# A change to a kernel

A Trainium2 kernel in Tile. Each change is traced through the code before it is run; then its result is given, and at the end why.

## The inputs

From the reference program:

~~~python
D_MODEL = 1024
BATCH = 1
SEQ = 1024
DEPTH = 1
RET_HEADS = 4
RET_DK = 128
RET_DV = 256
RET_CHUNK = 128
SWA_HEADS = 8
SWA_KV_HEADS = 2
SWA_DH = 64
WINDOW = 128
D_FF = 4 * D_MODEL
EPS = 1e-6
RET_QK = RET_HEADS * RET_DK
RET_V = RET_HEADS * RET_DV
SWA_Q = SWA_HEADS * SWA_DH
SWA_KV = SWA_KV_HEADS * SWA_DH
IN_SPLITS = (RET_QK, RET_QK, RET_V, RET_V, SWA_Q, SWA_KV, SWA_KV, D_MODEL, D_MODEL)
D_IN = sum(IN_SPLITS)
SPLIT_IDX = tuple(int(i) for i in np.cumsum(IN_SPLITS)[:-1])
MIX_WIDTH = D_MODEL
POOL_WIDTH = MIX_WIDTH // 2
POOL_WINDOWS = (2, 4, 8, 16)
N_POOL_GROUPS = len(POOL_WINDOWS)
POOL_GROUP_WIDTH = POOL_WIDTH // N_POOL_GROUPS
ATTN_WIDTH = MIX_WIDTH - POOL_WIDTH
HEAD_DIM = 64
N_HEADS = ATTN_WIDTH // HEAD_DIM
IN_WIDTH = POOL_WIDTH + 3 * ATTN_WIDTH + N_HEADS
D_FF_2 = 4 * D_MODEL
BLOCK_Q = 128
LN_EPS = 1e-5
NEG_INF = -1e30
ALPHA = float((2.0 * DEPTH) ** 0.25)
BETA = float((8.0 * DEPTH) ** -0.25)
_drawn_inputs = setup_inputs
def setup_inputs(seed=0):
    out = dict(first_inputs(seed))
    for name, value in second_inputs(seed + 1).items():
        if name != "x":
            out[name + "_2"] = value
    return out
def setup_inputs(seed=0):
    import zlib
    import numpy as np
    out = dict(_drawn_inputs(seed))
    spreads = {}
    factors = {'post_mix_norm': 3.557,
     'pre_mlp_norm': 4.133,
     'post_mlp_norm': 4.521,
     'b_f_2': 4.328,
     'pool_scale_2': 3.191,
     'ln2_b_2': 2.667}
    for name, (base, spread) in spreads.items():
        noise = np.random.default_rng([zlib.crc32(name.encode()), seed]).standard_normal(out[name].shape)
        drawn = base * np.exp(spread * noise) if base else spread * noise
        out[name] = __import__('jax').numpy.asarray(drawn.astype(out[name].dtype))
    for name, factor in factors.items():
        out[name] = (out[name] * factor).astype(out[name].dtype)
    return out
~~~

## The kernel

This version passes the check below. Parts that the changes do not touch are left out, as marked.

~~~python
from contextlib import ExitStack
import numpy as np
import concourse.bass as bass
import concourse.tile as tile
from concourse import mybir
from concourse._compat import with_exitstack
F32 = mybir.dt.float32
R32 = mybir.dt.float32r
BF16 = mybir.dt.bfloat16
AF = mybir.ActivationFunctionType
ALU = mybir.AluOpType
T = 1024
D = 1024
EPS = 1e-6
LN_EPS = 1e-5
ALPHA = float(2.0 ** 0.25)
RET_H = 4
SWA_H = 8
ATT_H = 8
DH = 64
BIG = 3.0e38
class Act:
    def __init__(self, pool, nk, tag, name):
        self.pool, self.nk, self.tag, self.name = pool, nk, tag, name
        self.t = {}
    def tile(self, part, th, kp):
        key = (part, th, kp)
        if key not in self.t:
            self.t[key] = self.pool.tile(
                [128, 2, 512], R32, tag=self.tag, name=f"{self.name}{part}{th}{kp}")
        return self.t[key]
    def rhs(self, part, k, th):
        return self.tile(part, th, k // 2)[:, k % 2, :]
    def lhs(self, part, k, t):
        return self.tile(part, t // 4, k // 2)[:, k % 2, (t % 4) * 128:(t % 4 + 1) * 128]
@with_exitstack
def body(ctx, tc, I, out, cfg):
    nc = tc.nc
    pool = lambda name, **kw: ctx.enter_context(tc.tile_pool(name=name, **kw))
    cp = pool("const", bufs=1)
    sp = pool("sb", bufs=1)
    pp = pool("ps", bufs=1, space=bass.MemoryType.PSUM)
    dp = pool("dr", bufs=1, space=bass.MemoryType.DRAM)
    B = cfg
    def big(tag, dt=F32, name="big", shape=(128, 1024)):
        return sp.tile(list(shape), dt, tag=tag, name=name, bufs=B[tag])
    def half(tag="e", dt=F32, name="half", shape=(128, 512)):
        return sp.tile(list(shape), dt, tag=tag, name=name, bufs=B[tag])
    def small(w=8, name="small"):
        return sp.tile([128, w], F32, tag="s", name=name, bufs=B["s"])
    def psum(tag, shape=(128, 512)):
        return pp.tile(list(shape), F32, tag=tag, name="ps_" + tag, bufs=B["ps" + tag])
    act = nc.scalar.activation
    tt = nc.vector.tensor_tensor
    stt = nc.vector.scalar_tensor_tensor
    ptt = nc.gpsimd.tensor_tensor
    dma = nc.sync.dma_start
    def copy(out, in_, scale=1.0):
        act(out, in_, AF.Copy, scale=scale)
    def load(src, n=1024, name="raw", tag="raw"):
        t = sp.tile([128, 1040 if tag == "raw" else 1024], F32, tag=tag, name=name, bufs=B[tag])
        dma(out=t[:, :n], in_=src)
        return t
    def split(dst_h, dst_l, src):
        copy(dst_h, src)
        tt(dst_l, src, dst_h.bitcast(F32), ALU.subtract)
    def weights(src, n=1024, tag="w"):
        raw = load(src, n)
        wd = 1040 if tag == "w" else 1024
        h = sp.tile([128, wd], R32, tag=tag, name="wh", bufs=B[tag])
        l = sp.tile([128, wd], R32, tag=tag, name="wl", bufs=B[tag])
        split(h[:, :n], l[:, :n], raw[:, :n])
        return h, l
    PASSES = ((0, 0), (0, 1), (1, 0))
    def mm3_steps(ps, terms):
        n = 3 * len(terms)
        i = 0
        for L, R in terms:
            for a, b in PASSES:
                nc.tensor.matmul(ps, lhsT=L[a], rhs=R[b], start=i == 0, stop=i == n - 1)
                i += 1
            yield 3
    def run(steps):
        for _ in steps:
            pass
    def mm3(ps, terms):
        run(mm3_steps(ps, terms))
    def half_steps(w, a, th, nk, off, evict):
        ps = psum("m")
        yield from mm3_steps(ps, [([p[:, off + k * 128:off + (k + 1) * 128] for p in w],
                                   [a.rhs(0, k, th), a.rhs(1, k, th)]) for k in range(nk)])
        evict(th, ps)
    def unit_half(*args):
        run(half_steps(*args))
    def a_steps(src, a, evict, nk=8):
        w = weights(src, nk * 128)
        for th in range(2):
            yield from half_steps(w, a, th, nk, 0, evict)
    def unit_a(*args):
        run(a_steps(*args))
    def b_steps(srcs, a, evict, n):
        ws = [weights(s, 4 * n) for s in srcs]
        for t in range(8):
            ps = psum("m")
            yield from mm3_steps(ps[:, :n], [([a.lhs(0, k, t), a.lhs(1, k, t)],
                                              [p[:, (k % 4) * n:(k % 4 + 1) * n] for p in ws[k // 4]])
                                             for k in range(8)])
            evict(t, ps)
    def unit_b(*args):
        run(b_steps(*args))
    class Filler:
        def __init__(self):
            self.q = []
            self.credit = 0.0
        def add(self, *steps):
            self.q.extend(steps)
        def __call__(self, n):
            self.credit += n
            while self.credit > 0 and self.q:
                try:
                    self.credit -= next(self.q[0])
                except StopIteration:
                    self.q.pop(0)
            if not self.q:
                self.credit = 0.0
        def finish(self, steps):
            while any(s is steps for s in self.q):
                self(3)
        def drain(self):
            while self.q:
                self(3)
    fill = Filler()
    def rsqrt(dst, src):
        ptt(dst, src, mhalf[:, 0:1].to_broadcast(list(dst.shape)), ALU.pow)
    ident = cp.tile([128, 128], F32, name="ident")
    upper = cp.tile([128, 128], F32, name="upper")
    vec = cp.tile([128, 128], F32, name="vec")
    junk = cp.tile([128, 512], BF16, name="junk")
    dma(out=vec, in_=I["vec"])
    NV = {}
    o = 0
    for nm, w in VEC:
        NV[nm] = vec[:, o:o + w]
        o += w
    mhalf = NV["mhalf"]
    hT = Act(sp, 8, "a", "hT")
    hT.pool = type("P", (), {"tile": lambda self, s, d, tag, name: sp.tile(s, d, tag=tag, name=name, bufs=B[tag])})()
    APOOL = hT.pool
    def new_act(nk, name):
        return Act(APOOL, nk, "a", name)
    ssq = [big("a", name="ssq", shape=(128, 2, 512)) for _ in range(2)]
    def load_xT(th):
        for kp in range(4):
            raw = load(I["xT"][th, kp], name="xTraw", tag="a")
            h, l = hT.tile(0, th, kp), hT.tile(1, th, kp)
            for j in range(2):
                k = 2 * kp + j
                g = NV["g_pre"][:, k:k + 1]
                s = raw[:, j * 512:(j + 1) * 512]
                copy(h[:, j, :], s, scale=g)
                stt(l[:, j, :], s, g, h[:, j, :].bitcast(F32), ALU.mult, ALU.subtract)
            S = ssq[th].rearrange("p j t -> p (j t)")
            if kp == 0:
                act(S, raw, AF.Square)
            else:
                act(raw, raw, AF.Square)
                ptt(S, S, raw, ALU.add)
    r = cp.tile([128, 8], F32, name="r")
    Rbc = big("gain", name="Rbc")
    def sumsq(dst, src_halves):
        for i, s in enumerate(src_halves):
            act(junk, s, AF.Square, accum_out=dst[:, i:i + 1])
    def load_r():
        ones = half("e", name="ones", shape=(128, 128))
        nc.vector.memset(ones, 1.0)
        for th in range(2):
            S = ssq[th]
            tt(S[:, 0, :], S[:, 0, :], S[:, 1, :], ALU.add)
            ps = psum("x")
            for j in range(4):
                nc.tensor.matmul(ps[:, j:j + 1], lhsT=S[:, 0, j * 128:(j + 1) * 128], rhs=ones[:, 0:1],
                                 start=True, stop=True)
            rt = r[:, 4 * th:4 * th + 4]
            nc.vector.tensor_scalar(rt, ps[:, 0:4], 1.0 / D, EPS, ALU.mult, ALU.add)
            rsqrt(rt, rt)
            ps = psum("x")
            for j in range(4):
                dg = half("h", name="dg", shape=(128, 128))
                nc.vector.tensor_scalar(dg, ident, r[:, 4 * th + j:4 * th + j + 1], None, ALU.mult)
                nc.tensor.matmul(ps[:, j * 128:(j + 1) * 128], lhsT=ones, rhs=dg, start=True, stop=True)
            copy(Rbc[:, th * 512:(th + 1) * 512], ps)
    def ths(th):
        return slice(th * 512, (th + 1) * 512)
    def stack_q(dst):
        def ev(th, ps, scaled=True):
            q = half("e", name="q32")
            H = half("e", R32, name="qH")
            L = half("e", R32, name="qL")
            if scaled:
                tt(q, ps, Rbc[:, ths(th)], ALU.mult)
            else:
                copy(q, ps)
            split(H, L, q)
            for i in range(2):
                s = slice(i * 64, (i + 1) * 64)
                dma(out=dst[i][0:64, ths(th)].bitcast(F32), in_=H[s].bitcast(F32))
                dma(out=dst[i][64:128, ths(th)].bitcast(F32), in_=L[s].bitcast(F32))
        return ev
    def stack_k(dst_h, dst_l):
        def ev(th, ps, scaled=True):
            q = half("e", name="k32")
            H = half("e", R32, name="kH")
            L = half("e", R32, name="kL")
            if scaled:
                tt(q, ps, Rbc[:, ths(th)], ALU.mult)
            else:
                copy(q, ps)
            split(H, L, q)
            for i in range(2):
                s = slice(i * 64, (i + 1) * 64)
                for o in (0, 64):
                    dma(out=dst_h[i][o:o + 64, ths(th)].bitcast(F32), in_=H[s].bitcast(F32))
                    dma(out=dst_l[i][o:o + 64, ths(th)].bitcast(F32), in_=L[s].bitcast(F32))
        return ev
    swa_d = [[dp.tile([256, T], F32, name=f"swa{p}{g}") for g in range(2)] for p in range(2)]
    def store_heads(dst, o2, cols):
        for p in range(2):
            dma(out=dst[p][:, cols].rearrange("(h d) i -> d h i", d=64), in_=o2[p * 64:(p + 1) * 64])
    def swa_scores(g, n, bias, qs, kh, kl):
        W = 256 if n else 128
# ... lines 231 to 257 left out
    def swa_values(g, n, VV, p, j0, nb):
        pts = []
        for b in range(nb):
# ... lines 261 to 263 left out
            H = half("pt", R32, name="PTh")
            L = half("pt", R32, name="PTl")
# ... lines 266 to 268 left out
        o2 = psum("x")
        for b, (H, L) in enumerate(pts):
# ... lines 271 to 273 left out
        os = half("pt", name="os", shape=(128, 4, 128))
        copy(os.rearrange("p r i -> p (r i)"), o2)
        store_heads([swa_d[p][g] for p in range(2)], os, slice(n * 128, (n + 1) * 128))
    nsink = cp.tile([128, 8], F32, name="nsink")
    zr_d = [dp.tile([128, T], F32, name=f"zr{m}") for m in range(8)]
    zs_d = [dp.tile([128, T], F32, name=f"zs{m}") for m in range(8)]
    ms_d = [dp.tile([128, T], F32, name=f"ms{m}") for m in range(8)]
    def gate(src, m, dst):
        def ev(th, ps):
            z = half("e", name="z")
            tt(z, ps, Rbc[:, ths(th)], ALU.mult)
            dma(out=dst[m][:, ths(th)], in_=z)
        return a_steps(src, hT, ev)
    def act_from_dram(a, k, summands, tag="e"):
        for th in range(2):
            ts = []
            for tiles in summands:
                t = half(tag, name="rel")
                o = 0
                for x in tiles:
                    n = x.shape[0]
                    dma(out=t[o:o + n, :], in_=x[:, ths(th)])
                    o += n
                ts.append(t)
            if len(ts) == 2:
                tt(ts[0], ts[0], ts[1], ALU.add)
            split(a.rhs(0, k, th), a.rhs(1, k, th), ts[0])
    def head_qk(h):
        qT = big("t", name="qT")
        kT = big("t", name="kT")
        for i, dst in enumerate((qT, kT)):
            unit_a(wA[14 + 2 * h + i], hT,
                   lambda th, ps: tt(dst[:, ths(th)], ps, Rbc[:, ths(th)], ALU.mult))
        return qT, kT
    def head_vg(h):
        v = [big("t", name="v", shape=(128, 4, 256)) for _ in range(2)]
        sg = [big("t", name="sg", shape=(128, 4, 256)) for _ in range(2)]
        def ev_v(t, ps):
            copy(v[t // 4][:, t % 4, :], ps[:, :256], scale=r[:, t:t + 1])
        def ev_g(t, ps):
            s = half("h", name="sig", shape=(128, 256))
            act(s, ps[:, :256], AF.Sigmoid, scale=r[:, t:t + 1])
            stt(sg[t // 4][:, t % 4, :], ps[:, :256], r[:, t:t + 1], s, ALU.mult, ALU.mult)
        unit_b(I["w_in_b"][2 * h], hT, ev_v, 256)
        unit_b(I["w_in_b"][2 * h + 1], hT, ev_g, 256)
        return v, sg
    load_xT(0)
    dma(out=ident, in_=I["ident"])
    dma(out=upper, in_=I["upper"])
    nc.vector.tensor_scalar(nsink, NV["sinks"], -1.0, None, ALU.mult)
    wA = I["w_in_a"]
    kh = [big("a", R32, "kh") for _ in range(2)]
    kl = [big("a", R32, "kl") for _ in range(2)]
    VVs = [big("a", R32, "VV", (128, 8, 128)) for _ in range(2)]
    ev_k = stack_k(kh, kl)
    wk = weights(wA[0])
    wv = weights(wA[1])
    load_xT(1)
    load_r()
    def ev_v(th, ps):
        v = half("e", name="v32")
        tt(v, ps, Rbc[:, ths(th)], ALU.mult)
        pt = psum("x", (128, 4, 128))
        for j in range(4):
            nc.tensor.transpose(pt[:, j, :], v[:, j * 128:(j + 1) * 128], ident)
        for g in range(2):
            V = VVs[g][:, 4 * th:4 * th + 4, :]
            split(V[:, :, 0:64], V[:, :, 64:128], pt[:, :, g * 64:(g + 1) * 64])
    for th in range(2):
        unit_half(wk, hT, th, 8, 0, ev_k)
        unit_half(wv, hT, th, 8, 0, ev_v)
    def q_units(g):
        qs = [big("a", R32, "qs") for _ in range(4)]
        for j in range(2):
            unit_a(wA[2 + 2 * g + j], hT, stack_q(qs[2 * j:2 * j + 2]))
        return qs
    def q_steps(g, qs):
        for j in range(2):
            yield from a_steps(wA[2 + 2 * g + j], hT, stack_q(qs[2 * j:2 * j + 2]))
    def new_qs():
        return [big("a", R32, "qs") for _ in range(4)]
    qs = [new_qs(), None]
    run(q_steps(0, qs[0]))
    def swa_bias(g):
        bias = big("gain", name="bias")
        dma(out=bias, in_=I["swa_bias"][g])
        return bias
    items = [(g, n) for g in range(2) for n in range(8)]
    bias = [swa_bias(0), None]
    state = {}
    def scores(i):
        if i >= len(items):
            return
        g, n = items[i]
        if bias[g] is None:
            bias[g] = swa_bias(g)
        state[i] = swa_scores(g, n, bias[g], qs[g], kh[g], kl[g])
    scores(0)
    qs[1] = new_qs()
# ... lines 373 to 377 left out
    def load_swa(g):
        for k in range(2):
            act_from_dram(swaT, 2 * g + k, [[swa_d[p][g][k * 128:(k + 1) * 128, :]] for p in range(2)])
# ... lines 381 to 392 left out
    for m in range(8):
# ... lines 394 to 396 left out
        act(z[:, :1024], z[:, :1024], AF.Sigmoid)
        def ev(th, ps):
            y = half("e", name="ys")
            tt(y, ps, z[:, ths(th)], ALU.mult)
            dma(out=ms_d[m][:, ths(th)], in_=y)
        for th in range(2):
# ... lines 403 to 405 left out
    def retention(h, qT, kT, v, sg):
# ... lines 407 to 424 left out
        def finish(n):
            pt = psum("x")[:, :256]
            for j in range(2):
                nc.tensor.transpose(pt[:, j * 128:(j + 1) * 128], ys[n][:, j * 128:(j + 1) * 128], ident)
            H, L = (retT.tile(p, n // 4, h)[:, :, (n % 4) * 128:(n % 4 + 1) * 128] for p in range(2))
            split(H, L, pt.rearrange("p (k i) -> p k i", k=2))
# ... lines 431 to 464 left out
        qk = head_qk(h) if h else qk0
# ... lines 466 to 470 left out
    for m in range(8):
        z = load(zr_d[m], name="zr", tag="t")
        act(z[:, :1024], z[:, :1024], AF.Sigmoid)
        ys = load(ms_d[m], name="ysl", tag="t")
        def ev(th, ps):
            y = half("e", name="yr")
            tt(y, ps, z[:, ths(th)], ALU.mult)
            ptt(y, y, ys[:, ths(th)], ALU.add)
            split(mT.rhs(0, m, th), mT.rhs(1, m, th), y)
        unit_a(I["w_ret_out"][m], retT, ev)
    def out_rows(wsrc):
        return [weights(wsrc[k * 128:(k + 1) * 128, :], tag="t" if k < 3 else "a") for k in range(8)]
    def natural(a, ws, t, ks):
        res = []
        for hf in range(2):
            ps = psum("m")
            mm3(ps, [([a.lhs(0, k, t), a.lhs(1, k, t)], [p[:, ths(hf)] for p in w])
                     for k, w in zip(ks, ws)])
            res.append(ps)
        return res
    def mean_rsqrt(ssq, eps):
        m = small()
        tt(m[:, 0:1], ssq[:, 0:1], ssq[:, 1:2], ALU.add)
        nc.vector.tensor_scalar(m[:, 1:2], m[:, 0:1], 1.0 / D, eps, ALU.mult, ALU.add)
        rsqrt(m[:, 2:3], m[:, 1:2])
        return m[:, 2:3]
    def to_act(a, t, halves_of):
        th, o = t // 4, (t % 4) * 128
        for kp in range(4):
            pt = psum("x", (128, 2, 256))
            for kk in range(2):
                for j in range(2):
# ... lines 503 to 505 left out
            split(a.tile(0, th, kp)[:, :, o:o + 256], a.tile(1, th, kp)[:, :, o:o + 256], pt)
    def gain(name):
        t = big("gain", name=name)
        dma(out=t, in_=I[name].partition_broadcast(128))
        return t
    x1_d = [dp.tile([128, D], F32, name=f"x1{t}") for t in range(8)]
    x2_d = [dp.tile([128, D], F32, name=f"x2{t}") for t in range(8)]
    ws = out_rows(I["w_out"])
# ... lines 514 to 517 left out
        ps = natural(mT, ws, t, range(8))
# ... lines 519 to 525 left out
        for hf in range(2):
# ... lines 527 to 532 left out
        for hf in range(2):
# ... lines 534 to 536 left out
    def mlp(a, w_up, w_dn, first, final, late=lambda t: None):
        acc = [None] * 8
        for g in range(8):
            uT = new_act(4, "uT")
            def ev_of(k):
                def ev(th, ps):
                    rl = half("e", name="relu")
                    act(rl, ps, AF.Relu)
                    H, L = uT.rhs(0, k, th), uT.rhs(1, k, th)
                    act(H, rl, AF.Square)
                    ptt(rl, rl, rl, ALU.mult)
                    tt(L, rl, H.bitcast(F32), ALU.subtract)
                return ev
            if g == 0:
                wu = [weights(w_up[k]) for k in range(3)]
                for th in range(2):
                    for k in range(3):
                        unit_half(wu[k], a, th, 8, 0, ev_of(k))
                unit_a(w_up[3], a, ev_of(3))
            else:
                for k in range(4):
                    unit_a(w_up[4 * g + k], a, ev_of(k))
            ws = [weights(w_dn[(4 * g + k) * 128:(4 * g + k + 1) * 128, :], tag="t" if k < 3 else "w") for k in range(4)]
            for t in range(8):
                ps = natural(uT, ws, t, range(4))
                if g == 7:
                    late(t)
                if g == 0:
                    acc[t] = first(t, ps)
                else:
                    for hf in range(2):
                        tt(acc[t][:, ths(hf)], ps[hf], acc[t][:, ths(hf)], ALU.add)
                if g == 7:
                    final(t, acc[t])
    def first1(t, ps):
        acc = big("a", name="acc")
        for hf in range(2):
            copy(acc[:, ths(hf)], ps[hf])
        return acc
    x2T = new_act(8, "x2T")
    pend = []
    def final1(t, acc):
        if t == 0:
            pend.append(gain("post_mlp_norm"))
# ... lines 581 to 587 left out
        dma(out=x2_d[t], in_=acc)
# ... lines 589 to 591 left out
    def late1(t):
        if t in (3, 5, 7):
            to_act(x2T, t - 3, pend[t - 2:t])
    mlp(h2T, I["w_up"], I["w_down"], first1, final1, late1)
    VV = [[big("a", R32, "VV2", (128, 2, 4, 128)) for _ in range(4)] for _ in range(2)]
    F = cp.tile([128, 8, 8], F32, name="F")
    def unit_v(b):
        def ev(t, ps):
            V = VV[b][t // 2][:, t % 2]
            split(V[:, :, 0:64], V[:, :, 64:128], ps[:, 0:256].rearrange("p (h d) -> p h d", h=4))
            tt(F[:, t, 4 * b:4 * b + 4], ps[:, 256:260], NV["b_f"][:, 4 * b:4 * b + 4], ALU.add)
        return b_steps(I["w_in2_b"][b], x2T, ev, 260)
    crow_d = dp.tile([64, 128], F32, name="crow")
    def decay_sums():
        ap = half("h", name="lsa", shape=(128, 4, 64))
        bp = half("h", name="lsb", shape=(128, 4, 64))
        y, mn, s, z = (ap[:, i, :] for i in range(4))
        q, pre = bp[:, 0, :], bp[:, 1, :]
        f = F.rearrange("p t h -> p (t h)")
        stt(y, f, -1.0, f, ALU.mult, ALU.max)
        act(y, y, AF.Exp, scale=-1.0)
        nc.vector.tensor_scalar(mn, f, 0.0, None, ALU.min)
        nc.vector.tensor_scalar(q, y, 2.0, None, ALU.add)
        nc.vector.reciprocal(q, q)
        tt(s, y, q, ALU.mult)
        tt(z, s, s, ALU.mult)
        nc.vector.tensor_scalar(q, z, 1.0 / 15, None, ALU.mult)
        for d in (13, 11, 9, 7, 5, 3):
            stt(q, q, 1.0 / d, z, ALU.add, ALU.mult)
        stt(q, q, 1.0, s, ALU.add, ALU.mult)
        stt(mn, q, -2.0, mn, ALU.mult, ALU.add)
        nc.vector.memset(pre[:, 0:8], 0.0)
        for t in range(1, 8):
            tt(pre[:, 8 * t:8 * t + 8], pre[:, 8 * t - 8:8 * t], mn[:, 8 * t - 8:8 * t], ALU.add)
        ones = half("e", name="ones2", shape=(128, 128))
        nc.vector.memset(ones, 1.0)
        ps = psum("x")
        nc.tensor.matmul(ps[:, :64], lhsT=upper, rhs=mn, start=True, stop=False)
        nc.tensor.matmul(ps[:, :64], lhsT=ones, rhs=pre, start=False, stop=True)
        copy(y, ps[:, :64], scale=-8.0)
        ps2 = psum("x")
        nc.tensor.transpose(ps2[:64, :128], y, ident)
        row = half("h", name="crow_sb", shape=(128, 128))
        copy(row[:64, :], ps2[:64, :128])
        dma(out=crow_d, in_=row[:64, :])
    wA2 = I["w_in2_a"]
    def qk_steps(m, qs, kh, kl):
        eq, ek = stack_q(qs), stack_k(kh, kl)
        yield from a_steps(wA2[2 * m], x2T, lambda th, ps: eq(th, ps, False))
        yield from a_steps(wA2[2 * m + 1], x2T, lambda th, ps: ek(th, ps, False))
    pool_d = [dp.tile([128, T], F32, name=f"pool{g}") for g in range(4)]
    att_d = [[dp.tile([64, T], F32, name=f"att{p}{h}") for h in range(8)] for p in range(2)]
    def pool_unit(g):
        raw = load(I["pool_w"][g], 128)
        pw = half("h", R32, name="poolw", shape=(128, 2, 128))
        split(pw[:, 0, :], pw[:, 1, :], raw[:, :128])
        u = big("t", name="u")
        unit_a(wA2[8 + g], x2T, lambda th, ps: copy(u[:, ths(th)], ps))
        win = 2 << g
        src = u
        for i in range(g + 1):
            st = 1 << i
            dst = big("t", name="win")
            ptt(dst[:, st:], src[:, st:], src[:, :T - st], ALU.add)
            nc.gpsimd.tensor_copy(dst[:, :st], src[:, :st])
            src = dst
        tt(src[:, :16], src[:, :16], NV["pool_fix"][:, 16 * g:16 * g + 16], ALU.mult)
        stt(src, src, 1.0 / win, u, ALU.mult, ALU.subtract)
        return src, pw
    def pool_mix(g, src, pw):
        for th in range(2):
            H = half("e", R32, name="dh")
            L = half("e", R32, name="dl")
            split(H, L, src[:, ths(th)])
            ps = psum("m")
            mm3(ps, [([pw[:, i, :] for i in range(2)], [H, L])])
            o = half("e", name="po")
            copy(o, ps, scale=NV["pool_scale"][:, g:g + 1])
            dma(out=pool_d[g][:, ths(th)], in_=o)
    def att_bias(h):
        cb = big("gain", name="cb", shape=(128, 8, 128))
        dma(out=cb, in_=crow_d.rearrange("(t h) j -> h t j", h=8)[h].partition_broadcast(128))
        return cb.rearrange("p t j -> p (t j)")
    def att_scores(a, cb, q, kh, kl):
        ps_ = []
        st = small(16, "st2")
        for ii in range(2):
            i = 2 * a + ii
            W = (i + 1) * 128
            p = big("t", name="p2")
            qi = q[:, i * 128:(i + 1) * 128]
            prev = BIG
            for c0 in range(0, W, 512):
                cw = min(512, W - c0)
                s = psum("x")
                diag = c0 + cw == W
                nc.tensor.matmul(s[:, :cw], lhsT=qi, rhs=kh[:, c0:c0 + cw], start=True, stop=False)
                nc.tensor.matmul(s[:, :cw], lhsT=qi, rhs=kl[:, c0:c0 + cw], start=False, stop=not diag)
                if diag:
                    nc.tensor.matmul(s[:, cw - 128:cw], lhsT=identr, rhs=maskr, start=False, stop=True)
                nm = st[:, 4 * ii + c0 // 512:4 * ii + c0 // 512 + 1]
                nc.vector.tensor_tensor_reduce(
                    out=p[:, c0:c0 + cw], in0=s[:, :cw], in1=cb[:, c0:c0 + cw], scale=-0.125,
                    scalar=prev, op0=ALU.add, op1=ALU.min, accum_out=nm)
                prev = nm
            act(p[:, :W], p[:, :W], AF.Exp, bias=prev, scale=-1.0, accum_out=st[:, 8 + ii:9 + ii])
            ps_.append(p)
        nc.vector.reciprocal(st[:, 10:12], st[:, 8:10])
        for ii in range(2):
            W = (2 * a + ii + 1) * 128
            nc.vector.tensor_scalar(ps_[ii][:, :W], ps_[ii][:, :W], st[:, 10 + ii:11 + ii], None, ALU.mult)
        return ps_
    def att_values(h, a, ps_):
        o2 = psum("x")
        def pv(jp, n, H, L):
            for jj in range(2):
                j = 2 * jp + jj
                v = VV[h // 4][j // 2][:, j % 2, h % 4, :]
                oc = o2[:, 0:256] if (jp < a or jj == 0) else o2[:, 128:256]
                pc = slice(jj * 256, min(jj * 256 + 256, n))
                for P_ in (H, L):
                    nc.tensor.matmul(oc, lhsT=v, rhs=P_[:, pc], start=j == 0 and P_ is H,
                                     stop=j == 2 * a + 1 and P_ is L)
        pend = None
        for jp in range(a + 1):
            blocks = [(0, 0), (0, 1), (1, 0), (1, 1)] if jp < a else [(0, 0), (0, 1), (1, 1)]
            pt = psum("x")
            for s_, (jj, ii) in enumerate(blocks):
                j = 2 * jp + jj
                nc.tensor.transpose(pt[:, s_ * 128:(s_ + 1) * 128], ps_[ii][:, j * 128:(j + 1) * 128], ident)
            n = len(blocks) * 128
            H = half("pt", R32, name="PTh2")
            L = half("pt", R32, name="PTl2")
            split(H[:, :n], L[:, :n], pt[:, :n])
            fill(FB[h // 2])
            if pend:
                pv(*pend)
            pend = (jp, n, H, L)
        fill(FA[h // 2])
        pv(*pend)
        os = half("pt", name="os2", shape=(128, 1, 256))
        copy(os[:, 0, :], o2[:, :256])
        store_heads([att_d[p][h] for p in range(2)], os, slice(a * 256, (a + 1) * 256))
    identr = cp.tile([128, 128], R32, name="identr")
    copy(identr, ident)
    maskr = cp.tile([128, 128], R32, name="maskr")
    raw = load(I["causal"], 128)
    copy(maskr, raw[:, :128])
    def new_qk():
        return tuple([big("a", R32, nm) for _ in range(2)] for nm in ("qs2", "kh2", "kl2"))
    run(unit_v(0))
    u0 = pool_unit(0)
    u3 = pool_unit(3)
    run(unit_v(1))
    decay_sums()
    pool_mix(0, *u0)
    u2 = pool_unit(2)
    pool_mix(3, *u3)
    u1 = pool_unit(1)
    pool_mix(2, *u2)
    qk = [new_qk()]
    run(qk_steps(0, *qk[0]))
    pool_mix(1, *u1)
    catT = new_act(8, "catT")
    part = []
    rows2 = {}
    def out_row(wsrc, k, tag):
        return weights(wsrc[k * 128:(k + 1) * 128, :], tag=tag)
    def part_steps():
        for k in range(NP):
            act_from_dram(catT, k, [[pool_d[k]]])
        ws = [out_row(I["w_out_2"], k, "w") for k in range(NP)]
        for t in range(8):
            xr = load(x2_d[t], name="x2r")
            part.append(big("a", name="part"))
            for hf in range(2):
                ps = psum("m")
                yield from mm3_steps(ps, [([catT.lhs(0, k, t), catT.lhs(1, k, t)],
                                           [p[:, ths(hf)] for p in ws[k]]) for k in range(NP)])
                stt(part[t][:, ths(hf)], xr[:, ths(hf)], ALPHA, ps, ALU.mult, ALU.add)
    def att_load(k):
        act_from_dram(catT, 4 + k, [att_d[p][2 * k:2 * k + 2] for p in range(2)])
    items = [(m, i, a) for m in range(4) for i in range(2) for a in AORD]
    state = {}
    cbs = {}
    def scores(n):
        if n >= len(items):
            return
        m, i, a = items[n]
        h = 2 * m + i
        if h not in cbs:
            cbs[h] = att_bias(h)
        qs, kh, kl = qk[m]
        state[n] = att_scores(a, cbs[h], qs[i], kh[i], kl[i])
    scores(0)
    scores(1)
    for n, (m, i, a) in enumerate(items):
        if n % 8 == 0:
            if m < 3:
                qk.append(new_qk())
                nxt = qk_steps(m + 1, *qk[m + 1])
                fill.add(nxt)
            if m == 3:
                fill.add(part_steps())
                att_load(0)
                att_load(1)
        if n == 27:
            att_load(2)
        fill(FA[m])
        if n % 8 == 6:
            fill.finish(nxt)
        scores(n + 2)
        fill(FA[m])
        att_values(2 * m + i, a, state.pop(n))
    att_load(3)
    fill.drain()
    def layer_norm(zs, g, b, full=None):
        st = small(16, "lst")
        for hf in range(2):
            nc.vector.bn_stats(st[:, 6 * hf:6 * hf + 6], zs[hf])
        mv = small(8, "lmv")
        nc.vector.bn_aggr(mv[:, 0:2], st[:, 0:12].rearrange("p (c s) -> p c s", s=6))
        nc.vector.tensor_scalar(mv[:, 2:3], mv[:, 1:2], LN_EPS, None, ALU.add)
        rsqrt(mv[:, 3:4], mv[:, 2:3])
        for hf in range(2):
            z = zs[hf]
            nc.vector.tensor_scalar(z, z, mv[:, 0:1], mv[:, 3:4], ALU.subtract, ALU.mult)
            ptt(z, z, g[:, ths(hf)], ALU.mult)
            ptt(z, z, b[:, ths(hf)], ALU.add)
    for k in range(NP, 4):
        act_from_dram(catT, k, [[pool_d[k]]])
    ws = [out_row(I["w_out_2"], k, "t" if 4 <= k < 7 else "a") for k in range(NP, 8)]
    lg, lb = gain("ln1_g_2"), gain("ln1_b_2")
    x3T = new_act(8, "x3T")
    accs = []
    prev = []
    for t in range(8):
        ps = natural(catT, ws, t, range(NP, 8))
        if t in (3, 5, 7):
            to_act(x3T, t - 3, prev[t - 3:t - 1])
        zs = [half("e" if t % 2 else "pt", name="z1") for _ in range(2)]
        for hf in range(2):
            tt(zs[hf], ps[hf], part[t][:, ths(hf)], ALU.add)
        layer_norm(zs, lg, lb)
        x3 = dp.tile([128, D], F32, name=f"x3{t}")
        for hf in range(2):
            dma(out=x3[:, ths(hf)], in_=zs[hf])
        accs.append(x3)
        prev.append(zs)
    to_act(x3T, 6, prev[6:8])
    def first2(t, ps):
        acc = big("a", name="acc2")
        xr = load(accs[t], name="x3r")
        for hf in range(2):
            stt(acc[:, ths(hf)], xr[:, ths(hf)], ALPHA, ps[hf], ALU.mult, ALU.add)
        return acc
    gb = []
    def final2(t, acc):
        if t == 0:
            gb.append(gain("ln2_g_2"))
            gb.append(gain("ln2_b_2"))
        layer_norm([acc[:, ths(0)], acc[:, ths(1)]], *gb)
        dma(out=out[t * 128:(t + 1) * 128, :], in_=acc)
    mlp(x3T, I["w_mlp1"], I["w_mlp2"], first2, final2)
AORD = (3, 2, 1, 0)
NP = 3
FA = (2.6, 2.6, 2.6, 3.2)
FB = FA
SA, SB, SC = 8, 6, 8
RP, RC = 12, 4.5
VEC = [("g_pre", 8), ("sinks", 8), ("b_f", 8), ("pool_scale", 4), ("ret_w", 4), ("ret_kd", 4),
       ("ret_eps", 4), ("mhalf", 1), ("pool_fix", 64)]
CFG = {"a": 32, "t": 7, "e": 4, "pt": 4, "h": 4, "raw": 2, "w": 6, "gain": 2, "s": 20, "psm": 4, "psx": 4}
def _pack_a(w):
    K, N = w.shape
    return np.ascontiguousarray(
        w.reshape(K // 128, 128, N // 128, 128).transpose(2, 1, 0, 3).reshape(N // 128, 128, K))
def _pack_b(w):
    n = w.shape[1]
    return w.reshape(2, 4, 128, n).transpose(0, 2, 1, 3).reshape(2, 128, 4 * n)
def _constants():
# ... lines 873 to 876 left out
    c = {}
    c["ret_w"] = gam[None, :] ** (-p[:, None] - 1) * dk
    c["ret_kd"] = gam[None, :] ** (127 - p[:, None]) * dk
    c["ret_eps"] = EPS * gam[None, :] ** (-2 * (p[:, None] + 1))
# ... lines 881 to 895 left out
def host_arrays(inp):
    c = _constants()
    x = inp["x"][0]
    A = {}
# ... lines 900 to 942 left out
    for n, wd in VEC:
        vec[:, o:o + wd] = v[n] if n in v else c[n]
        o += wd
    A["vec"] = vec
    for n in ("swa_bias", "upper", "causal", "ident"):
        A[n] = c[n]
    return {n: np.ascontiguousarray(a) for n, a in A.items()}
def program(arrays, cfg=CFG):
    import concourse.bacc as bacc
    nc = bacc.Bacc("TRN2", target_bir_lowering=False, num_devices=1, dynamic_dma_scratch_size=1024)
    I = {n: nc.dram_tensor(f"in_{n}_dram", a.shape, F32, kind="ExternalInput").ap() for n, a in arrays.items()}
    out = nc.dram_tensor("out_0_dram", (T, D), F32, kind="ExternalOutput").ap()
    with tile.TileContext(nc) as tc:
        body(tc, I, out, cfg)
    return nc
def kernel(**inputs):
    from concourse.bass_utils import run_bass_kernel_spmd
    arrays = host_arrays(inputs)
    nc = program(arrays)
    r = run_bass_kernel_spmd(nc, [{f"in_{n}_dram": a for n, a in arrays.items()}], core_ids=[0])
    return r.results[0]["out_0_dram"].reshape(1, T, D)
~~~

## The check

Each version is built for the chip and then run in the instruction-level simulator with its race detector on. The run must end, and the outputs must be finite and agree with the reference within bounds. A version can fail by a data race, a semaphore race, a deadlock, NaN or inf, wrong values, a read of memory that it has not written, or a refusal by the build. The simulator fills memory that was never written with NaN and refuses most reads of bytes that still belong to an earlier tile. Tile gives a tile its slot at its first write; tiles of one tag take their slots in the order in which the code first writes them, while other ready work may be reordered; a deadlock over slots is found when the kernel is built. The race detector takes semaphore waits and drains, with what follows from them, as order. Queue order serves between TensorE's matmuls and transposes, except in the row-tile case below; on another engine it does not order a compute instruction's write after an earlier compute instruction's read, whatever the distance. It also counts as data races, when nothing orders them, two engines on one PSUM bank and 32-partition quadrant, reads included; two matmuls from different row tiles of one tiling mode into one bank and quadrant; and two Pool instructions in which different Q7 cores both read or both write the same 16 partitions, the cores being counted from each operand's start partition. A wait on an engine's compute instruction covers its earlier compute instructions. Most reads of SBUF or PSUM bytes last written under another tensor's name are refused, padding included.

## Change 1, to the kernel above

~~~diff
--- before.py
+++ after.py
@@ -64,12 +64,15 @@
     def split(dst_h, dst_l, src):
         copy(dst_h, src)
         tt(dst_l, src, dst_h.bitcast(F32), ALU.subtract)
-    def weights(src, n=1024, tag="w"):
-        raw = load(src, n)
+    def weights(src, n=1024, tag="w", cuts=1):
+        raw = sp.tile([128, 1040], F32, tag="raw", name="raw", bufs=B["raw"])
         wd = 1040 if tag == "w" else 1024
         h = sp.tile([128, wd], R32, tag=tag, name="wh", bufs=B[tag])
         l = sp.tile([128, wd], R32, tag=tag, name="wl", bufs=B[tag])
-        split(h[:, :n], l[:, :n], raw[:, :n])
+        for i in range(cuts):
+            c = slice(i * n // cuts, (i + 1) * n // cuts)
+            dma(out=raw[:, c], in_=src[:, c])
+            split(h[:, c], l[:, c], raw[:, c])
         return h, l
     PASSES = ((0, 0), (0, 1), (1, 0))
     def mm3_steps(ps, terms):
@@ -130,12 +133,13 @@
             while self.q:
                 self(3)
     fill = Filler()
+    def manual():
+        return tc.manual_schedule(engines={mybir.EngineType.PE}) if cfg.get("man", 0) else ExitStack()
     def rsqrt(dst, src):
         ptt(dst, src, mhalf[:, 0:1].to_broadcast(list(dst.shape)), ALU.pow)
     ident = cp.tile([128, 128], F32, name="ident")
     upper = cp.tile([128, 128], F32, name="upper")
     vec = cp.tile([128, 128], F32, name="vec")
-    junk = cp.tile([128, 512], BF16, name="junk")
     dma(out=vec, in_=I["vec"])
     NV = {}
     o = 0
@@ -143,32 +147,43 @@
         NV[nm] = vec[:, o:o + w]
         o += w
     mhalf = NV["mhalf"]
+    warm = cp.tile([128, 1], F32, name="warm")
+    nc.vector.memset(warm, 0.0)
+    copy(warm, warm)
     hT = Act(sp, 8, "a", "hT")
     hT.pool = type("P", (), {"tile": lambda self, s, d, tag, name: sp.tile(s, d, tag=tag, name=name, bufs=B[tag])})()
     APOOL = hT.pool
     def new_act(nk, name):
         return Act(APOOL, nk, "a", name)
     ssq = [big("a", name="ssq", shape=(128, 2, 512)) for _ in range(2)]
-    def load_xT(th):
-        for kp in range(4):
-            raw = load(I["xT"][th, kp], name="xTraw", tag="a")
-            h, l = hT.tile(0, th, kp), hT.tile(1, th, kp)
-            for j in range(2):
-                k = 2 * kp + j
-                g = NV["g_pre"][:, k:k + 1]
-                s = raw[:, j * 512:(j + 1) * 512]
-                copy(h[:, j, :], s, scale=g)
-                stt(l[:, j, :], s, g, h[:, j, :].bitcast(F32), ALU.mult, ALU.subtract)
-            S = ssq[th].rearrange("p j t -> p (j t)")
-            if kp == 0:
-                act(S, raw, AF.Square)
-            else:
-                act(raw, raw, AF.Square)
-                ptt(S, S, raw, ALU.add)
+    xraw = {}
+    def load_xT(th, kp, cut=False):
+        raw = sp.tile([128, 1024], F32, tag="t", name="xTraw", bufs=B["t"])
+        xraw[th, kp] = raw
+        if not cut:
+            dma(out=raw, in_=I["xT"][th, kp])
+        h, l = hT.tile(0, th, kp), hT.tile(1, th, kp)
+        for j in range(2):
+            k = 2 * kp + j
+            g = NV["g_pre"][:, k:k + 1]
+            s = raw[:, j * 512:(j + 1) * 512]
+            if cut:
+                dma(out=s, in_=I["xT"][th, kp][:, j * 512:(j + 1) * 512])
+            copy(h[:, j, :], s, scale=g)
+            stt(l[:, j, :], s, g, h[:, j, :].bitcast(F32), ALU.mult, ALU.subtract)
+    def square(th, kp):
+        S = ssq[th].rearrange("p j t -> p (j t)")
+        raw = xraw[th, kp]
+        if kp == 0:
+            act(S, raw, AF.Square)
+        else:
+            act(raw, raw, AF.Square)
+            ptt(S, S, raw, ALU.add)
     r = cp.tile([128, 8], F32, name="r")
     Rbc = big("gain", name="Rbc")
     def sumsq(dst, src_halves):
         for i, s in enumerate(src_halves):
+            junk = half("h", BF16, name="junk")
             act(junk, s, AF.Square, accum_out=dst[:, i:i + 1])
     def load_r():
         ones = half("e", name="ones", shape=(128, 128))
@@ -317,18 +332,26 @@
         unit_b(I["w_in_b"][2 * h], hT, ev_v, 256)
         unit_b(I["w_in_b"][2 * h + 1], hT, ev_g, 256)
         return v, sg
-    load_xT(0)
-    dma(out=ident, in_=I["ident"])
-    dma(out=upper, in_=I["upper"])
+    wA = I["w_in_a"]
+    with tc.manual_schedule(engines={mybir.EngineType.SP}):
+        wk = weights(wA[0], cuts=2)
+        load_xT(0, 0, True)
+        wv = weights(wA[1], cuts=2)
+        load_xT(0, 1)
+        dma(out=ident, in_=I["ident"])
+        load_xT(0, 2)
+        load_xT(0, 3)
+        dma(out=upper, in_=I["upper"])
+        for kp in range(4):
+            load_xT(1, kp)
+    for th in range(2):
+        for kp in range(4):
+            square(th, kp)
     nc.vector.tensor_scalar(nsink, NV["sinks"], -1.0, None, ALU.mult)
-    wA = I["w_in_a"]
     kh = [big("a", R32, "kh") for _ in range(2)]
     kl = [big("a", R32, "kl") for _ in range(2)]
     VVs = [big("a", R32, "VV", (128, 8, 128)) for _ in range(2)]
     ev_k = stack_k(kh, kl)
-    wk = weights(wA[0])
-    wv = weights(wA[1])
-    load_xT(1)
     load_r()
     def ev_v(th, ps):
         v = half("e", name="v32")
@@ -483,7 +506,7 @@
     def natural(a, ws, t, ks):
         res = []
         for hf in range(2):
-            ps = psum("m")
+            ps = psum(NT[hf])
             mm3(ps, [([a.lhs(0, k, t), a.lhs(1, k, t)], [p[:, ths(hf)] for p in w])
                      for k, w in zip(ks, ws)])
             res.append(ps)
@@ -635,18 +658,21 @@
         copy(row[:64, :], ps2[:64, :128])
         dma(out=crow_d, in_=row[:64, :])
     wA2 = I["w_in2_a"]
-    def qk_steps(m, qs, kh, kl):
-        eq, ek = stack_q(qs), stack_k(kh, kl)
-        yield from a_steps(wA2[2 * m], x2T, lambda th, ps: eq(th, ps, False))
-        yield from a_steps(wA2[2 * m + 1], x2T, lambda th, ps: ek(th, ps, False))
+    def q_unit(m, qs, kh, kl):
+        ev = stack_q(qs)
+        return a_steps(wA2[2 * m], x2T, lambda th, ps: ev(th, ps, False))
+    def k_unit(m, qs, kh, kl):
+        ev = stack_k(kh, kl)
+        return a_steps(wA2[2 * m + 1], x2T, lambda th, ps: ev(th, ps, False))
     pool_d = [dp.tile([128, T], F32, name=f"pool{g}") for g in range(4)]
     att_d = [[dp.tile([64, T], F32, name=f"att{p}{h}") for h in range(8)] for p in range(2)]
-    def pool_unit(g):
+    pooled = {}
+    def pool_steps(g):
         raw = load(I["pool_w"][g], 128)
         pw = half("h", R32, name="poolw", shape=(128, 2, 128))
         split(pw[:, 0, :], pw[:, 1, :], raw[:, :128])
         u = big("t", name="u")
-        unit_a(wA2[8 + g], x2T, lambda th, ps: copy(u[:, ths(th)], ps))
+        yield from a_steps(wA2[8 + g], x2T, lambda th, ps: copy(u[:, ths(th)], ps))
         win = 2 << g
         src = u
         for i in range(g + 1):
@@ -657,14 +683,15 @@
             src = dst
         tt(src[:, :16], src[:, :16], NV["pool_fix"][:, 16 * g:16 * g + 16], ALU.mult)
         stt(src, src, 1.0 / win, u, ALU.mult, ALU.subtract)
-        return src, pw
-    def pool_mix(g, src, pw):
+        pooled[g] = src, pw
+    def mix_steps(g):
+        src, pw = pooled.pop(g)
         for th in range(2):
             H = half("e", R32, name="dh")
             L = half("e", R32, name="dl")
             split(H, L, src[:, ths(th)])
             ps = psum("m")
-            mm3(ps, [([pw[:, i, :] for i in range(2)], [H, L])])
+            yield from mm3_steps(ps, [([pw[:, i, :] for i in range(2)], [H, L])])
             o = half("e", name="po")
             copy(o, ps, scale=NV["pool_scale"][:, g:g + 1])
             dma(out=pool_d[g][:, ths(th)], in_=o)
@@ -672,8 +699,7 @@
         cb = big("gain", name="cb", shape=(128, 8, 128))
         dma(out=cb, in_=crow_d.rearrange("(t h) j -> h t j", h=8)[h].partition_broadcast(128))
         return cb.rearrange("p t j -> p (t j)")
-    def att_scores(a, cb, q, kh, kl):
-        ps_ = []
+    def att_scores(a, cb, q, kh, kl, ps_):
         st = small(16, "st2")
         for ii in range(2):
             i = 2 * a + ii
@@ -694,25 +720,34 @@
                     out=p[:, c0:c0 + cw], in0=s[:, :cw], in1=cb[:, c0:c0 + cw], scale=-0.125,
                     scalar=prev, op0=ALU.add, op1=ALU.min, accum_out=nm)
                 prev = nm
+                yield
             act(p[:, :W], p[:, :W], AF.Exp, bias=prev, scale=-1.0, accum_out=st[:, 8 + ii:9 + ii])
             ps_.append(p)
         nc.vector.reciprocal(st[:, 10:12], st[:, 8:10])
         for ii in range(2):
             W = (2 * a + ii + 1) * 128
             nc.vector.tensor_scalar(ps_[ii][:, :W], ps_[ii][:, :W], st[:, 10 + ii:11 + ii], None, ALU.mult)
-        return ps_
-    def att_values(h, a, ps_):
+    hi_q, lo_q = [], []
+    def pv(part, c):
+        h, a, jp, n, o2, P_ = c
+        for jj in range(2):
+            j = 2 * jp + jj
+            v = VV[h // 4][j // 2][:, j % 2, h % 4, :]
+            oc = o2[:, 0:256] if (jp < a or jj == 0) else o2[:, 128:256]
+            pc = slice(jj * 256, min(jj * 256 + 256, n))
+            nc.tensor.matmul(oc, lhsT=v, rhs=P_[part][:, pc], start=j == 0 and part == 0,
+                             stop=j == 2 * a + 1 and part == 1)
+        if part == 1 and jp == a:
+            os = half("h", name="os2", shape=(128, 1, 256))
+            copy(os[:, 0, :], o2[:, :256])
+            store_heads([att_d[p][h] for p in range(2)], os, slice(a * 256, (a + 1) * 256))
+    def values_pop(nh, nl):
+        while len(hi_q) > nh:
+            pv(0, hi_q.pop(0))
+        while len(lo_q) > nl:
+            pv(1, lo_q.pop(0))
+    def att_values(h, a, ps_, rate, nxt_scores):
         o2 = psum("x")
-        def pv(jp, n, H, L):
-            for jj in range(2):
-                j = 2 * jp + jj
-                v = VV[h // 4][j // 2][:, j % 2, h % 4, :]
-                oc = o2[:, 0:256] if (jp < a or jj == 0) else o2[:, 128:256]
-                pc = slice(jj * 256, min(jj * 256 + 256, n))
-                for P_ in (H, L):
-                    nc.tensor.matmul(oc, lhsT=v, rhs=P_[:, pc], start=j == 0 and P_ is H,
-                                     stop=j == 2 * a + 1 and P_ is L)
-        pend = None
         for jp in range(a + 1):
             blocks = [(0, 0), (0, 1), (1, 0), (1, 1)] if jp < a else [(0, 0), (0, 1), (1, 1)]
             pt = psum("x")
@@ -723,35 +758,26 @@
             H = half("pt", R32, name="PTh2")
             L = half("pt", R32, name="PTl2")
             split(H[:, :n], L[:, :n], pt[:, :n])
-            fill(FB[h // 2])
-            if pend:
-                pv(*pend)
-            pend = (jp, n, H, L)
-        fill(FA[h // 2])
-        pv(*pend)
-        os = half("pt", name="os2", shape=(128, 1, 256))
-        copy(os[:, 0, :], o2[:, :256])
-        store_heads([att_d[p][h] for p in range(2)], os, slice(a * 256, (a + 1) * 256))
+            c = (h, a, jp, n, o2, (H, L))
+            hi_q.append(c)
+            lo_q.append(c)
+            nxt_scores(a + 1 - jp)
+            fill(rate)
+            values_pop(1, 2)
     identr = cp.tile([128, 128], R32, name="identr")
     copy(identr, ident)
     maskr = cp.tile([128, 128], R32, name="maskr")
     raw = load(I["causal"], 128)
     copy(maskr, raw[:, :128])
     def new_qk():
-        return tuple([big("a", R32, nm) for _ in range(2)] for nm in ("qs2", "kh2", "kl2"))
+        return ([big("a", R32, "qs2") for _ in range(2)], [big("a", R32, "kh2") for _ in range(2)],
+                [big("a", R32, "kl2"), sp.tile([128, 1024], R32, tag="w", name="kl2", bufs=B["w"])])
     run(unit_v(0))
-    u0 = pool_unit(0)
-    u3 = pool_unit(3)
     run(unit_v(1))
+    qk = [new_qk()]
     decay_sums()
-    pool_mix(0, *u0)
-    u2 = pool_unit(2)
-    pool_mix(3, *u3)
-    u1 = pool_unit(1)
-    pool_mix(2, *u2)
-    qk = [new_qk()]
-    run(qk_steps(0, *qk[0]))
-    pool_mix(1, *u1)
+    run(q_unit(0, *qk[0]))
+    run(k_unit(0, *qk[0]))
     catT = new_act(8, "catT")
     part = []
     rows2 = {}
@@ -760,7 +786,7 @@
     def part_steps():
         for k in range(NP):
             act_from_dram(catT, k, [[pool_d[k]]])
-        ws = [out_row(I["w_out_2"], k, "w") for k in range(NP)]
+        ws = [out_row(I["w_out_2"], k, "w" if k < 2 else "a") for k in range(NP)]
         for t in range(8):
             xr = load(x2_d[t], name="x2r")
             part.append(big("a", name="part"))
@@ -775,37 +801,49 @@
     state = {}
     cbs = {}
     def scores(n):
-        if n >= len(items):
-            return
         m, i, a = items[n]
         h = 2 * m + i
         if h not in cbs:
             cbs[h] = att_bias(h)
         qs, kh, kl = qk[m]
-        state[n] = att_scores(a, cbs[h], qs[i], kh[i], kl[i])
-    scores(0)
-    scores(1)
-    for n, (m, i, a) in enumerate(items):
-        if n % 8 == 0:
-            if m < 3:
-                qk.append(new_qk())
-                nxt = qk_steps(m + 1, *qk[m + 1])
-                fill.add(nxt)
-            if m == 3:
-                fill.add(part_steps())
+        state[n] = []
+        return att_scores(a, cbs[h], qs[i], kh[i], kl[i], state[n])
+    pool = [lambda g=g: pool_steps(g) for g in range(4)]
+    mix = [lambda g=g: mix_steps(g) for g in range(4)]
+    plan = ((pool[3], lambda: nxt), (mix[3], pool[2], lambda: nxt),
+            (mix[2], pool[1], lambda: nxt, pool[0], mix[1]), (mix[0], part_steps))
+    with manual():
+        for n in range(LA):
+            run(scores(n))
+        for n, (m, i, a) in enumerate(items):
+            if n % 8 == 0:
+                if m < 3:
+                    qk.append(new_qk())
+                    nxt = k_unit(m + 1, *qk[m + 1])
+                    fill.add(q_unit(m + 1, *qk[m + 1]))
+                fill.add(*[f() for f in plan[m]])
+            if n == 25:
                 att_load(0)
                 att_load(1)
-        if n == 27:
-            att_load(2)
-        fill(FA[m])
-        if n % 8 == 6:
-            fill.finish(nxt)
-        scores(n + 2)
-        fill(FA[m])
-        att_values(2 * m + i, a, state.pop(n))
-    att_load(3)
-    fill.drain()
-    def layer_norm(zs, g, b, full=None):
+            if n == 27:
+                att_load(2)
+            if n % 8 == 8 - LA:
+                fill.finish(nxt)
+            sc = scores(n + LA) if n + LA < len(items) else iter(())
+            left = [0] if n + LA >= len(items) else [4 if items[n + LA][2] > 1 else 2]
+            def nxt_scores(chunks):
+                k = -(-left[0] // chunks)
+                for _ in range(k):
+                    next(sc, None)
+                    fill(FA[m])
+                left[0] -= k
+                if chunks == 1:
+                    run(sc)
+            att_values(2 * m + i, a, state.pop(n), FB[m], nxt_scores)
+        values_pop(0, 0)
+        att_load(3)
+        fill.drain()
+    def layer_norm(zs, g, b, fast):
         st = small(16, "lst")
         for hf in range(2):
             nc.vector.bn_stats(st[:, 6 * hf:6 * hf + 6], zs[hf])
@@ -813,8 +851,14 @@
         nc.vector.bn_aggr(mv[:, 0:2], st[:, 0:12].rearrange("p (c s) -> p c s", s=6))
         nc.vector.tensor_scalar(mv[:, 2:3], mv[:, 1:2], LN_EPS, None, ALU.add)
         rsqrt(mv[:, 3:4], mv[:, 2:3])
+        if fast:
+            for hf in range(2):
+                stt(zs[hf], zs[hf], mv[:, 0:1], g[:, ths(hf)], ALU.subtract, ALU.mult)
         for hf in range(2):
             z = zs[hf]
+            if fast:
+                stt(z, z, mv[:, 3:4], b[:, ths(hf)], ALU.mult, ALU.add)
+                continue
             nc.vector.tensor_scalar(z, z, mv[:, 0:1], mv[:, 3:4], ALU.subtract, ALU.mult)
             ptt(z, z, g[:, ths(hf)], ALU.mult)
             ptt(z, z, b[:, ths(hf)], ALU.add)
@@ -832,7 +876,7 @@
         zs = [half("e" if t % 2 else "pt", name="z1") for _ in range(2)]
         for hf in range(2):
             tt(zs[hf], ps[hf], part[t][:, ths(hf)], ALU.add)
-        layer_norm(zs, lg, lb)
+        layer_norm(zs, lg, lb, t >= FL)
         x3 = dp.tile([128, D], F32, name=f"x3{t}")
         for hf in range(2):
             dma(out=x3[:, ths(hf)], in_=zs[hf])
@@ -850,18 +894,23 @@
         if t == 0:
             gb.append(gain("ln2_g_2"))
             gb.append(gain("ln2_b_2"))
-        layer_norm([acc[:, ths(0)], acc[:, ths(1)]], *gb)
-        dma(out=out[t * 128:(t + 1) * 128, :], in_=acc)
+        layer_norm([acc[:, ths(0)], acc[:, ths(1)]], *gb, t >= FL2)
+        for hf in range(2):
+            dma(out=out[t * 128:(t + 1) * 128, ths(hf)], in_=acc[:, ths(hf)])
     mlp(x3T, I["w_mlp1"], I["w_mlp2"], first2, final2)
 AORD = (3, 2, 1, 0)
 NP = 3
-FA = (2.6, 2.6, 2.6, 3.2)
+FL = 6
+FL2 = 6
+NT = "mx"
+LA = 2
+FA = (3.3, 3.5, 4.5, 3.5)
 FB = FA
 SA, SB, SC = 8, 6, 8
 RP, RC = 12, 4.5
 VEC = [("g_pre", 8), ("sinks", 8), ("b_f", 8), ("pool_scale", 4), ("ret_w", 4), ("ret_kd", 4),
        ("ret_eps", 4), ("mhalf", 1), ("pool_fix", 64)]
-CFG = {"a": 32, "t": 7, "e": 4, "pt": 4, "h": 4, "raw": 2, "w": 6, "gain": 2, "s": 20, "psm": 4, "psx": 4}
+CFG = {"a": 32, "t": 7, "e": 4, "pt": 5, "h": 4, "raw": 2, "w": 6, "gain": 2, "s": 20, "psm": 3, "psx": 5}
 def _pack_a(w):
     K, N = w.shape
     return np.ascontiguousarray(
@@ -952,7 +1001,7 @@
     nc = bacc.Bacc("TRN2", target_bir_lowering=False, num_devices=1, dynamic_dma_scratch_size=1024)
     I = {n: nc.dram_tensor(f"in_{n}_dram", a.shape, F32, kind="ExternalInput").ap() for n, a in arrays.items()}
     out = nc.dram_tensor("out_0_dram", (T, D), F32, kind="ExternalOutput").ap()
-    with tile.TileContext(nc) as tc:
+    with tile.TileContext(nc, schedule_with_timeline_sim=bool(cfg.get("tls", 1))) as tc:
         body(tc, I, out, cfg)
     return nc
 def kernel(**inputs):
~~~

### Trace

1. The diff in order.
- `weights`: own raw tile (tag "raw"), DMA and split in `cuts` column pieces.
- `manual()`: an empty `ExitStack` unless cfg has "man".
- `junk`: leaves the const pool for tag "h". `warm` [128,1] is added.
- `load_xT(th, kp, cut)`: raw moves from tag "a" to tag "t"; the squares move to `square(th, kp)`.
- Prologue: wk, wv and eight `load_xT` under a manual SP schedule, then eight `square` calls, then kh/kl/VVs and `load_r`.
- `natural`: PSUM tags "m" and "x" by half.
- q/k units are split; `pool_steps` and `mix_steps` are generators fed to the filler.
- `att_scores` is a generator; `pv` is queued in `hi_q`/`lo_q`; os2 moves to tag "h"; one `kl2` moves to tag "w".
- `part_steps`: third weight pair moves to tag "a". The main loop uses `plan`.
- `layer_norm` gains a `fast` form; the final store is by halves.
- CFG: pt 5, psm 3, psx 5. TileContext gains a timeline flag.

2. `weights` with cuts=2, n=1024: pieces [0:512] and [512:1024]. Each piece is loaded by `dma(out=raw[:, c], in_=src[:, c])` before `split` reads it. With n=1040 (unit_v: 4*260) and cuts=1, c is 0:1040 and raw is 1040 wide. Every byte read is written first under the same name, so the piecewise form is sound.

3. `warm` is memset before `copy(warm, warm)`, and nothing else reads it. `junk = half("h", BF16, ...)` is [128,512] bf16, 1024 bytes in a 2048-byte slot, written by `act` with a separate `accum_out`. It holds no slot for long.

4. The prologue, by tags. Question: eight xT raws now go through `tag="t"` with `B["t"]` = 7; what frees the first slot? The raws in write order are (0,0), (0,1), (0,2), (0,3), (1,0), (1,1), (1,2), which fill slots 1 to 7. The eighth, (1,3), takes its slot at `dma(out=raw, in_=I["xT"][th, kp])` and needs one of the seven released. No other "t" tile has been written yet.

5. A raw is released only after all its accessors. For each (th, kp) these are the two `copy`/`stt` pairs and, through `xraw[th, kp]`, the `square` call. For (0,0) the last access is `act(S, raw, AF.Square)`. For kp > 0 it is `ptt(S, S, raw, ALU.add)`, which needs S already written by the kp=0 call of that th. So every one of the seven releases depends on a write to `ssq[0]` (four raws) or `ssq[1]` (three raws).

6. Can `square(0, 0)` overtake the blocked `load_xT(1, 3)`? Only SP is in the manual schedule, so ACT may take ready work out of code order, and raw(0,0) has landed. By engine order alone the square could run. Its destination is the remaining matter: S is `ssq[0]`, made by `big("a", ...)`, and it gets its slot at its first write, which is that same `act`.

7. Write order on tag "a". The `tile()` call for ssq comes early but gives no slot. The code's first writes on "a" are, per `load_xT`, `copy(h[:, j, :], ...)` for hT part 0 and `stt(l[:, j, :], ...)` for part 1. That is 16 tiles, ending with h and l of (1,3). After them comes `ssq[0]` in `square(0,0)`, 17th, and `ssq[1]`, 18th. Tag "a" has 32 slots, so room is not short, but tiles of one tag are first written in code order. Thus `ssq[0]` waits for the first writes of h(1,3) and l(1,3).

8. Closing the loop: h(1,3) is written by `copy(h[:, j, :], s, scale=g)` from raw(1,3). That raw waits for a "t" slot. The slot waits for a square. The square waits for `ssq[0]` or `ssq[1]`, which come after h(1,3) in tag "a". The cycle is complete, and no other tile can break it: all seven holders end in an ssq write. In the version before, raw lived in tag "a" and the square followed inside the same `kp` trip, so only hT tiles of earlier trips stood ahead of ssq. The cycle is over slots and is met while the kernel is being scheduled.

9. Remaining places, PSUM: 3 + 5 = 8 banks. `natural` takes one tile of each tag, and `to_act` (partly left out) uses "x" too. `o2` of an item gets its slot at the first `pv(0, ...)`. With one hi and two lo entries waiting, at the a=1, a=0, a=3 boundary two o2 are live, beside pt and s tiles, within five.

10. pt count, before a pop at entry c: `hi_q` holds c-1 and c, `lo_q` holds c-2, c-1 and c. Live tiles are L(c-2), H(c-1), L(c-1), H(c), L(c): five, equal to the new `pt` of 5. The flags hold too: start is j == 0 with part 0, stop is the last j with part 1, and the hi part of any entry is popped before its lo.

11. Generators: `pooled.pop(g)` in `mix_steps` runs lazily, and the plan puts pool 3 before mix 3, 2 before 2, 1 before 1, and pool 0 before mix 0. `fill.finish(nxt)` at n % 8 == 6 forces k_unit(m+1) before `scores` for the next m, and q_unit stands ahead of it. `part_steps` reads pool_d 0 to 2, all mixed by then. Tag "t" also carries u and win beside p2 here; up to six p2 with a held src fill seven, which is tight but transposes can still free p2.

12. The fast `layer_norm`: (z - mean)*g, then times rstd plus b, is the same algebra, with SBUF operands legal for VectorE.

13. Space: pt adds 2048 bytes, junk drops 1024 and warm adds a little. A hand total, 230976 bytes for the version before, is above 224 KiB though that version passes, so the total as the allocator forms it cannot be reproduced here. A refusal for space stays possible but unshown.

14. Weighing: the cycle of steps 4 to 8 is in the prologue, holds on every schedule that keeps tag order, and is met at build time. The space question is weaker. The forecast is a deadlock over slots, between tag "t" (raw(1,3)) and tag "a" (ssq).

Verdict before the run: it deadlocks (chance of passing: 12 in 100).

### Result

The version deadlocked.

~~~text
DeadlockException: Deadlock detected!
Tile xTraw_185 (needed by I-186, InstDMACopy from kernel.py::164) is waiting for a slot of tag 't' of pool 'sb' (bufs=7); all of that tag's slots are held by xTraw_117, xTraw_135, xTraw_144, xTraw_152, xTraw_161, xTraw_169, xTraw_177.
Tile wh_492 (needed by I-495, InstActivation from kernel.py::59) is waiting for a slot of tag 'w' of pool 'sb' (bufs=6); all of that tag's slots are held by wh_109, wh_127, wh_416, wl_110, wl_128, wl_417.
Tile ps_m_375 (needed by I-376, InstMatmult from kernel.py::83) is waiting for a slot of tag 'm' of pool 'ps' (bufs=3); all of that tag's slots are held by ps_m_261, ps_m_300, ps_m_336.
Tile raw_781 (needed by I-784, InstDMACopy from kernel.py::74) is waiting for a slot of tag 'raw' (without tag= or offset=, a tile's tag is its name) of pool 'sb' (bufs=2); all of that tag's slots are held by raw_491, raw_602.
If the tiles on a line above must be live at the same time, raise bufs= for their tag or give some of them another tag.
  line 1010, in kernel: nc = program(arrays)
  line 1004, in program: with tile.TileContext(nc, schedule_with_timeline_sim=bool(cfg.get("tls", 1))) as tc:
~~~

## Trying a fix

Steps 4 to 8 found this fault. `xTraw_185` is raw(1,3); the seven holders of tag "t", `xTraw_117` to `xTraw_177`, each await a square, whose `ssq` tile stands behind h(1,3) on tag "a". The "w", "m" and "raw" lines follow from it. The squares of `ssq[0]` must precede raw(1,3).

~~~diff
--- before.py
+++ after.py
@@ -345,7 +345,7 @@
         for kp in range(4):
             load_xT(1, kp)
-    for th in range(2):
-        for kp in range(4):
-            square(th, kp)
+            square(0, kp)
+    for kp in range(4):
+        square(1, kp)
     nc.vector.tensor_scalar(nsink, NV["sinks"], -1.0, None, ALU.mult)
     kh = [big("a", R32, "kh") for _ in range(2)]
~~~

`ssq[0]` now takes its "a" slot right after h(1,0) and l(1,0), so `square(0, 0)` can release a "t" slot before raw(1,3) asks for one. `ssq[1]` still follows h(1,3), which no longer waits in a circle. The squares add no SP instruction, and the prologue needs fewer than 32 "a" slots. The risk lies in what the first fault hid: the space total, and the tight "t", "pt" and PSUM counts of the reworked attention loop. Chance of passing: 72 in 100.

The patched version passed the check.

The pass confirms that the cycle over slots was the fault and shows that nothing hidden behind it fails the check; no chip ran the patched version. It cures the fault, and no load is moved or dropped. Given up is the place of `square(0, 0)`, `square(0, 1)` and `square(0, 2)` behind all eight loads; `square(0, 3)` still follows them all.

"The squares of `ssq[0]` must precede raw(1,3)" asks too much: one released slot is enough, and `square(0, 0)` alone ahead of raw(1,3) would release that of raw(0,0).

## Why change 1 failed

The deciding rule is stated with the check: tiles of one tag are first written in code order, even where the tag has room. So a square could not go ahead of the blocked load.

Before the change each `kp` trip called its own `act` or `ptt` right after the splits, so a raw needed no later load to be released, and both `ssq` tiles were written before the later trips of their half.

The message lists only full tags, so that `ssq` waits by order comes from this rule; the patch, which changes only where the squares stand in the code, bears it out.

On a chip. The build stops while the instructions are being ordered, so no program exists and nothing reaches a chip.

The trace in hindsight. The forecast was right, and by the true cause. Steps 4 to 8 name the blocked load and its seven holders, which the message bears out, and the `ssq` order, which follows from the rule of the check.

Step 8 errs on the earlier version: "only hT tiles of earlier trips stood ahead of ssq". `ssq[0]` was preceded by raw, h and l of its own kp 0 trip, and no earlier one.

Step 11 errs: "up to six p2 with a held src fill seven". `pool_steps` with a window above 2 holds `u` and two `win` tiles at once, so up to nine tiles are wanted of seven slots. The patched version leaves those lines alone and passes.

The space doubt of step 13 is settled by that pass with the same pool sizes. Step 3 errs in "a 2048-byte slot", and step 13's 230976 rests on it. Every printed "h" tile takes at most 1024 bytes, and with four "h" slots of that size the total for the version before is 226880, below 224 KiB (229376).

To carry over. When loads are hoisted ahead of the work that releases their tiles, count the loads against the tag's `bufs`, then check whether the releasing work first writes a tile that code order places, within its own tag, behind a tile fed by the blocked load.
